# A change to a kernel

A Trainium2 kernel in raw Bass. Each change is traced through the code before it is run; then its result is given, and at the end why.

## The inputs

From the reference program:

~~~python
D_MODEL = 2048
BATCH = 1
SEQ = 512
DEPTH = 2
DEC_BATCH = 8
DEC_SEQ = 1
PAST_LEN = 2048
PAGE_SIZE = 128
N_EVEN = (DEPTH + 1) // 2
N_ODD = DEPTH // 2
BRANCH = D_MODEL // 2
HA = 4
DVA = BRANCH // HA
DKA = DVA // 2
GLA_RANK = 16
GLA_TAU = 16.0
GLA_CHUNK = 64
HB = 4
DVB = BRANCH // HB
DKB = DVB // 2
RET_CHUNK = 128
ROPE_BASE = 10000.0
HC = 8
DC = BRANCH // HC
SB_BLOCK = 128
SB_OFFSET_NEAR = 4.0
SB_OFFSET_FAR = 10.0
DG = 8
DGC = BRANCH // DG
D_CHUNK = 128
RMS_EPS = 1e-6
EVEN_SIZES = (HA * DKA, HA * DKA, HA * DVA, GLA_RANK, HA * DVA, HB * DKB, HB * DKB, HB * DVB, HB * DVB)
ODD_SIZES = (HC * DC, HC * DC, HC * DC, HC * DC, BRANCH, BRANCH, BRANCH)
W_EVEN = HA * DVA + HB * DVB
W_ODD = HC * DC + BRANCH
kernel_name = 'hybrid_gla_retnet_stickbreak_chunkmlp_step'
~~~

The reference program's inputs, by name, type and shape:

~~~text
x_prompt: float32 [1, 512, 2048]
x_sample: float32 [8, 1, 2048]
state_gla: float32 [1, 8, 4, 128, 256]
state_ret: float32 [1, 8, 4, 128, 256]
cache_k: float32 [1, 160, 128, 8, 128]
cache_v: float32 [1, 160, 128, 8, 128]
page_table: int32 [8, 16]
c_prompt: float32 [1, 2048]
c_sample: float32 [8, 2048]
e_norm_g: float32 [1, 2048]
e_w_ada: float32 [1, 2048, 6144]
e_b_ada: float32 [1, 6144]
e_w_in: float32 [1, 2048, 6160]
e_w_a2: float32 [1, 16, 512]
e_b_a: float32 [1, 512]
e_gla_norm_g: float32 [1, 1024]
e_ret_norm_g: float32 [1, 1024]
e_w_out: float32 [1, 2048, 2048]
o_norm_g: float32 [1, 2048]
o_w_ada: float32 [1, 2048, 6144]
o_b_ada: float32 [1, 6144]
o_w_in: float32 [1, 2048, 7168]
o_q_norm_g: float32 [1, 128]
o_k_norm_g: float32 [1, 128]
o_sb_offset: float32 [1, 8]
o_v_norm_g: float32 [1, 1024]
o_w_s: float32 [1, 8, 128, 128]
o_b_s: float32 [1, 8, 128]
o_w_out: float32 [1, 2048, 2048]
~~~

## The kernel

This version passes the check below. Parts that the changes do not touch are left out, as marked.

~~~python
from contextlib import ExitStack
import numpy as np
import concourse.bass as bass
from concourse import mybir
F32 = mybir.dt.float32
F32R = mybir.dt.float32r
I32 = mybir.dt.int32
ALU = mybir.AluOpType
ACT = mybir.ActivationFunctionType
P = 128
D = 2048
KC = D // P
T = 512
# ... lines 14 to 16 left out
NT = T // P
HEADS = 4
# ... lines 19 to 22 left out
HC = 8
# ... lines 24 to 28 left out
SB_OFF = {0: 0, 1: 512, 3: 896, 2: 1024}
SB_ALL = 1280
# ... lines 31 to 55 left out
def constants():
# ... lines 57 to 66 left out
        m, last = to_mid[:, n * CH], upto[:, n * CH + CH - 1]
# ... lines 68 to 74 left out
    pick = np.zeros((P, HC))
    for q in range(4):
        for e in range(2):
            pick[32 * q + 2 * q + e, 4 * e + q] = 1.0
    c["pick"] = pick
# ... lines 80 to 89 left out
    m, last = CH // 2, CH
    sm = np.zeros((HEADS, 32))
    for tile in range(NT):
# ... lines 93 to 97 left out
CHIP = ("ident", "cum_mid", "cum_small", "chunk_mask", "below", "from_key", "upto_t", "swap", "pick", "fold9")
def build(nc, a, o, cst):
    ctx = ExitStack()
    with ctx:
        def sb(name, shape, dt=F32):
            return ctx.enter_context(nc.sbuf_tensor(name, shape, dt))
        sems = {}
        def s(name):
            if name not in sems:
                sems[name] = ctx.enter_context(nc.semaphore(name))
            return sems[name]
# ... lines 109 to 118 left out
        cm = {k: sb("c_" + k, list(cst[k].shape)) for k in CHIP}
        ident = cm["ident"]
        ones = sb("ones", [P, P])
        mod = [sb("mod0", [P, 48, 9]), sb("mod1", [P, 48, 9])]
        cols = sb("cols", [P, 154])
        per_head = sb("per_head", [P, 3, HC])
# ... lines 125 to 127 left out
        def region(n):
            at = used[0]
            used[0] += n
            assert used[0] <= 16600, used[0]
            return arena[:, at:at + n]
        mrow = region(512)
        G = [region(N) for _ in range(6)]
        t0_at = used[0]
        tmp = [region(N) for _ in range(5)]
        base = used[0]
        la = region(NT * T).rearrange("p (t k) -> p t k", t=NT)
# ... lines 139 to 141 left out
        vtok = region(NT * 256).rearrange("p (t d) -> p t d", t=NT)
        ktok = region(NT * P).rearrange("p (t d) -> p t d", t=NT)
        carry = region(8 * 256).rearrange("p (n d) -> p n d", n=8)
        st = region(8 * 256).rearrange("p (n d) -> p n d", n=8)
        S = region(2 * 256).rearrange("p (n d) -> p n d", n=2)
        sdec = region(32)
        lah = region(512).rearrange("p (t k) -> p t k", t=NT)
        sct = region(512).rearrange("p (t k) -> p t k", t=NT)
# ... lines 150 to 152 left out
        def values(i, b):
            if not (isinstance(i, int) and i == 2 * HEADS - 1):
# ... lines 155 to 170 left out
        za = region(SB_ALL)
        ktok1 = region(512).rearrange("p (t d) -> p t d", t=NT)
        vtok1 = region(512).rearrange("p (t d) -> p t d", t=NT)
        vntok = tmp[2][:, 0:T].rearrange("p (t d) -> p t d", t=NT)
        wst = region(P)
# ... lines 176 to 178 left out
        brow = mrow
        qb = region(1024)
# ... lines 181 to 185 left out
        g01, g23, g45 = (arena[:, 512 + 2 * N * n:512 + 2 * N * n + 2 * N] for n in range(3))
        OS = region(64).rearrange("p (h b) -> p h b", h=HC)
        GS = region(64).rearrange("p (h b) -> p h b", h=HC)
        zs = [region(128), mod[0].rearrange("p c n -> p (c n)")[:, 248:376]]
# ... lines 190 to 195 stand in the diff
        ptab = sb("ptab", [1, NB * NPAGE], I32)
        yrow = arena[0:NB, base:base + D]
        yo = [arena[:, base + D + 512 * n:base + D + 512 * n + 512] for n in range(2)]
        pt = [ctx.enter_context(nc.psum_tensor(f"pt{n}", [P, 2, 512], F32)) for n in range(2)]
        m012 = ctx.enter_context(nc.psum_tensor("m012", [P, 1536], F32))
        m3 = ctx.enter_context(nc.psum_tensor("m3", [P, 512], F32))
        M = [m012[:, 512 * n:512 * n + 512] for n in range(3)] + [m3[:, :]]
# ... lines 203 to 221 left out
        def by_turn(i, turns, value):
            if isinstance(i, int):
# ... lines 224 to 228 left out
        def unit(name, i, u):
            sl = slot_of[place(name, i if isinstance(i, int) else 1, u)]
# ... lines 231 to 239 left out
        def before(name, i, u, turns):
# ... lines 241 to 243 left out
            js = [i] if isinstance(i, int) else range(*turns)
# ... lines 245 to 255 left out
        class Chain:
            def __init__(self, eng, name):
                self.eng, self.name, self.base, self.at, self.n = eng, name, 0, 0, 0
            def body(self, i, first, per):
                self.at, self.n = self.base + (i - first) * per, 0
            def end(self, iters, per):
                assert self.n == per, (self.name, self.n)
                self.base += iters * per
                self.at, self.n = self.base, 0
            def __call__(self, ins):
                ins.then_inc(s(self.name), 1)
                self.n += 1
                self.eng.wait_ge(s(self.name), self.at + self.n)
            def straight(self):
                self.base, self.at, self.n = self.base + self.n, self.base + self.n, 0
# ... lines 271 to 274 left out
        def _(sp):
# ... lines 276 to 279 left out
            def load(name, i, u, src, turns):
# ... lines 281 to 287 left out
                sp.dma_start(raw[:, sl, :].rearrange("p (c n) -> p c n", c=src.shape[1]), src)\
                    .then_inc(s(f"raw{sl}"), 16)
            def load_tile(name, i, u, hh, w, col, turns=None):
                load(name, i, u, w[:, 8 * hh:8 * hh + 8, bass.ds(col, P)], turns)
            def load_mod(name, i, u, n, w, col, turns=None):
                load(name, i, u, w[:, 2 * n:2 * n + 2, bass.ds(col, 512)], turns)
# ... lines 294 to 314 left out
            at = 0
            for name, k in (("e_norm_g", 16), ("o_norm_g", 16), ("e_gla_norm_g", 8), ("e_ret_norm_g", 8),
                            ("o_v_norm_g", 8), ("o_q_norm_g", 1), ("o_k_norm_g", 1)):
                first(rowb[at:at + k, :], a[name].rearrange("o (r c) -> (o r) c", c=P))
                at += k
# ... lines 320 to 328 left out
            for n, src in enumerate((a["o_sb_offset"][0, :], a["o_w_s"][0, :, 0, 0], a["o_b_s"][0, :, 0])):
                with nc.allow_non_contiguous_dma(reason="eight scalars"):
                    const(per_head[:, n, :], src.partition_broadcast(P))
# ... lines 332 to 432 left out
        def _(pe):
            def mm(out, lhsT, rhs, start=True, stop=True):
                return pe.matmul(out, lhsT, rhs, start=start, stop=stop, skip_group_check=True)
# ... lines 436 to 443 left out
            def tile_unit(name, i, u, hh, par, stage, mix=None, turn_=None, part=(0, 8), half=None):
                b = unit_ready(name, i, u)
                turn_ = hh if turn_ is None else turn_
                for k in range(*part):
                    c, at = 8 * hh + k, 8 * turn_ + k
                    if stage is not None:
                        pe.wait_ge(s("act_ready"), 16 * stage + at + 1)
# ... lines 451 to 518 left out
            def feature_sum(src, big, small_, done):
                mm(big, ones[:, :], src[:, 0:T])
                mm(small_, ones[:, :], src[:, T:N]).then_inc(s(done), 1)
# ... lines 522 to 541 left out
            def decay_gates():
# ... lines 543 to 545 left out
                for t in range(3):
                    last = mm(M[t], ra_rows[:, P * t:P * t + P], wa2)
# ... lines 548 to 550 left out
                mm(M[0], ra_rows[:, 3 * P:4 * P], wa2)
                for h in range(HEADS):
                    last = mm(M[1][:, 8 * h:8 * h + 8], wa2[:, P * h:P * h + P], ra_rows[:, T:N])
                last.then_inc(s("la_x"), 1)
                yield
            def first0(i, gla):
                pe.wait_ge(s("evac"), i * 6 + (T_L0 + 2))
                if isinstance(i, int) and i == 0:
# ... lines 559 to 562 left out
                for t in range(NT):
# ... lines 564 to 572 left out
                if gla:
                    pe.wait_ge(s("lah"), i + 1)
                    for t in range(NT):
                        mm(M[0][:, P * t:P * t + P], lah[:, t, :], cm["cum_mid"][:, :])
                        last = mm(M[1][:, 6 * t:6 * t + 6], lah[:, t, :], cm["cum_small"][:, :])
                    last.then_inc(s("cum"), 1)
                else:
                    mm(M[0], cm["swap"][:, :], G[2][:, 0:T])
                    mm(M[1], cm["swap"][:, :], G[3][:, 0:T])
                    mm(M[2][:, 0:8], cm["swap"][:, :], G[2][:, T:N])
                    mm(M[2][:, 8:16], cm["swap"][:, :], G[3][:, T:N]).then_inc(s("swapped"), 1)
# ... lines 584 to 587 left out
                for t in range(NT):
                    tr(M[0][:, P * t:P * t + P], G[3][:, P * t:P * t + P])
                for t in range(NT):
                    last = mm(M[2][:, P * t:P * t + P], G[3][:, P * t:P * t + P], G[2][:, P * t:P * t + P])
# ... lines 592 to 595 left out
            def key_values(i, half):
# ... lines 597 to 600 left out
                for n in range(4 * half, 4 * half + 4):
                    r = CH * (n % 2)
                    last = mm(M[n % 2][:, 128 * (n % 4 - n % 2):128 * (n % 4 - n % 2) + 256],
                              ktok[r:r + CH, n // 2, :], vtok[r:r + CH, n // 2, :])
                last.then_inc(s("kv"), 1)
            def rest0(i):
# ... lines 607 to 610 left out
                for e in range(2):
                    for q in range(4):
                        last = mm(M[2][32 * q:32 * q + 32, 256 * e:256 * e + 256], q32, st[:, 2 * q + e, :])
# ... lines 614 to 616 left out
                for t in range(NT):
                    mm(M[t // 2][:, 256 * (t % 2):256 * (t % 2) + 256], sct[:, t, :], vtok[:, t, :],
                       start=(t % 2 == 0), stop=False)
                for n in range(1, NCH):
                    r, t = CH * (n % 2), n // 2
                    last = mm(M[t // 2][r:r + CH, 256 * (t % 2):256 * (t % 2) + 256], G[2][:, CH * n:CH * n + CH],
# ... lines 623 to 628 left out
                for d in range(2):
                    for t in range(NT):
                        tr(M[d][:, P * t:P * t + P], rows[:, t, P * d:P * d + P])
                    for e in range(2):
                        last = mm(M[2][:, 8 * d + 4 * e:8 * d + 4 * e + 4], rows[:, 4 + e, P * d:P * d + P],
                                  cm["pick"][:, 4 * e:4 * e + 4])
# ... lines 635 to 646 left out
            rest = rest0(2 * HEADS - 1)
            l0(2 * HEADS - 1, last_passed(rest0(2 * HEADS - 2), first0(2 * HEADS - 1, False), rest), FINE)
            for u, part in ((0, (0, 4)), (0, (4, 8)), (1, (0, 4)), (1, (4, 8)),
# ... lines 650 to 654 left out
                if u == 0:
                    go_on(rest)
                if u == 1 and part[0] == 0:
                    finish(rest)
# ... lines 659 to 662 left out
            def l1a_mix():
                for n in range(L1A_STEPS):
                    for r in range(4):
                        if n == Q_SUM[r]:
                            pe.wait_ge(s("q_sq"), r + 1)
                            for t in range(2):
                                mm(M[t], ones[:, :], tmp[t][:, 0:T])
                                last = mm(M[2][:, 8 * t:8 * t + 8], ones[:, :], tmp[t][:, T:N])
# ... lines 671 to 675 left out
            mix = l1a_mix()
            for j in range(4):
                walk("l1a", j, L1A_ORDER, j * 4 + T_L1A, T_L1A % 2, stage=2 if j == 0 else None, mix=mix)
            finish(mix)
# ... lines 680 to 686 stand in the diff
                if k == 0:
                    pe.wait_ge(s("s_weight"), i + 1)
                for p in (2 * k, 2 * k + 1):
                    slot = value_slot(p)
                    pe.wait_ge(s(f"page{slot}"), value_loads(i, p) * 16)
                    for q in range(4):
                        last = mm(M[3][32 * q:32 * q + NB, 0:256], wv[:, 8 * p:8 * p + 8],
                                  pages[:, slot, 256 * q:256 * q + 256], start=(p == 0), stop=(p == NPAGE - 1))
                    last.then_inc(s("v_free"), 1)
# ... lines 696 to 708 stand in the diff
                    feature_sum(tmp[4], M[0], M[1][:, 0:8], "vd_ss")
                value_pages(i, 0)
                yield
                pe.wait_ge(s("k_sq"), i + 1)
                if first:
# ... lines 714 to 720 stand in the diff
                pe.wait_ge(s("vn"), i + 1)
                tr(M[2][0:NB, P:2 * P], tmp[2][:, T:N]).then_inc(s("p0"), 1)
                value_pages(i, 1)
                yield
                pe.wait_ge(s("evac"), i * 5 + (T_L1B + 2))
                pe.wait_ge(s("kn"), i + 1)
                for t in range(NT):
                    tr(M[0][:, P * t:P * t + P], G[0][:, P * t:P * t + P])
# ... lines 729 to 735 left out
                for b in range(NT):
                    mm(m012[:, SB_OFF[b]:SB_OFF[b] + T - P * b], G[0][:, P * b:P * b + P], tmp[1][:, P * b:T])
# ... lines 738 to 742 left out
                yield
                value_pages(i, 5)
                pe.wait_ge(s("rest"), i + 1)
                for b in range(NT):
# ... lines 747 to 755 stand in the diff
                yield
                value_pages(i, 7)
                pe.wait_ge(s("weight"), i + 1)
                for b in range(NT):
# ... lines 760 to 767 stand in the diff
                mix = mix1(i)
                walk("l1b", i, L1B_ORDER, i * 5 + T_L1B, (T_L1B + odd) % 2, mix=mix)
                finish(mix)
            l1b(0, 0)
# ... lines 772 to 775 left out
            def last_pick():
                pick(8)
                yield
            def transposed(j, t):
                pe.wait_ge(s("evac"), j * 2 + (T_OUT1 + t + 1))
                if not (isinstance(j, int) and j == 0):
# ... lines 782 to 784 left out
                for q in range(NT):
# ... lines 786 to 807 left out
        def _(act):
# ... lines 809 to 811 left out
            def hi(name, i, u):
# ... lines 813 to 815 left out
                if not (isinstance(n, int) and n < 2):
                    act.wait_ge(s("pe_tile"), n - 1)
                f(w_hi[:, tile_no(name, i if isinstance(i, int) else 0, u) % 2, :], raw[:, sl, :], ACT.Copy).then_inc(s("split_hi"), 1)
# ... lines 819 to 855 left out
            for t in range(NT):
# ... lines 857 to 893 left out
            def first0(i, gla):
                if gla:
                    f(lah, la[:, :, bass.ds(i * P, P)], ACT.Copy).then_inc(s("lah"), 1)
# ... lines 897 to 900 left out
                if gla:
# ... lines 902 to 905 left out
                    f(small[:, 24:32], sdec[:, bass.ds(i * NB, NB)], ACT.Copy).then_inc(s("decay"), 1)
# ... lines 907 to 910 left out
                f(ktok, M[0].rearrange("p (t d) -> p t d", t=NT), ACT.Copy).then_inc(s("ktok"), 1)
# ... lines 912 to 946 left out
            rest = rest0(2 * HEADS - 1)
# ... lines 948 to 1028 left out
            def mix1(i, odd):
# ... lines 1030 to 1048 left out
                else:
                    act.wait_ge(s("gated"), i)
# ... lines 1051 to 1060 left out
                f(vtok1, M[1].rearrange("p (t d) -> p t d", t=NT), ACT.Copy).then_inc(s("tok_a"), 1)
# ... lines 1062 to 1064 left out
                f(za, za, ACT.Ln, bias=1.0).then_inc(s("z_l"), 1)
# ... lines 1066 to 1082 left out
                f(za, z, ACT.Exp).then_inc(s("w_e"), 1)
# ... lines 1084 to 1102 left out
            act.wait_ge(s("g1_clamp"), HC)
            sigmoid(pair_c).then_inc(s("g1_sig"), 1)
            act.wait_ge(s("pe_tile"), tile_no("out1", 0, 0))
            for c in TAKE1:
                if c == TAKE1[0]:
                    act.wait_ge(s("gated"), HC - 1)
                if c == KC - 1:
                    act.wait_ge(s("gated"), HC)
# ... lines 1111 to 1113 left out
            act.wait_ge(s("kv_out"), 64 * HC)
# ... lines 1115 to 1137 left out
        def _(dve):
            step = Chain(dve, "dve_step")
            tt, ts_, stt, copy = dve.tensor_tensor, dve.tensor_scalar, dve.scalar_tensor_tensor, dve.tensor_copy
# ... lines 1141 to 1154 left out
            def mod_add(group, layer, col, bank):
                dve.wait_ge(s("mod_col"), group + 1)
                tt(mod[layer][:, bass.ds(col, 4), :], bank[:, 0:36].rearrange("p (j n) -> p j n", j=4),
                   cols[:, bass.ds(col + C_BADA[layer], 4)].unsqueeze(2).to_broadcast([P, 4, 9]),
                   ALU.add).then_inc(s("mod_read"), 1)
# ... lines 1160 to 1192 left out
            def norm(k, part):
# ... lines 1194 to 1201 left out
                tt(h4, h4, mod[k][:, cs, 1:9], ALU.add).then_inc(s("ns"), 1)
# ... lines 1203 to 1211 left out
                for c in range(4 * part, 4 * part + 4):
# ... lines 1213 to 1216 left out
                    stt(act_lo[:, c, 0:T], tmp[c % 4][:, 0:T], mod[k][:, c, 0:1],
                        act_hi[:, c, 0:T].bitcast(F32), ALU.add, ALU.subtract).then_inc(s("act_ready"), 1)
            def take(stage, c, at=None):
                dve.wait_ge(s("act_hi"), 16 * stage + (c if at is None else at) + 1)
# ... lines 1221 to 1223 left out
            dve.memset(ones[:, :], 1.0).then_inc(s("ones"), 1)
            dve.memset(M[2], 0.0)
            step(dve.memset(M[3], 0.0))
            dve.wait_ge(s("ones"), 1)
# ... lines 1228 to 1245 left out
            for c in range(KC):
# ... lines 1247 to 1249 left out
                else:
                    dve.wait_ge(s("x_acc"), c)
                    tt(tmp[4], tmp[4], tmp[2 + c % 2], ALU.add).then_inc(s("x_acc" if c < KC - 1 else "x_sq"), 1)
# ... lines 1253 to 1289 left out
            def evac0(i, mixing):
                def evac(k, x):
                    to = L0_TO[k]
# ... lines 1293 to 1304 left out
            def first0(i, gla):
# ... lines 1306 to 1314 left out
                else:
# ... lines 1316 to 1322 left out
                    tt(g23, g23, pair_a, ALU.add).then_inc(s("rotated"), 1)
                    dve.wait_ge(s("rotated"), i + (1 - HEADS))
                copy(q32[:, 0:NB], G[2][:, T:N])
                tt(G[2][:, 0:T], G[2][:, 0:T], up, ALU.mult)
                tt(G[3][:, 0:T], G[3][:, 0:T], down, ALU.mult).then_inc(s("qk"), 1)
                yield
                dve.wait_ge(s("st_in"), i * 16 + 16)
                step(tt(st, st, small[:, 24:32].unsqueeze(2).to_broadcast([P, NB, 256]), ALU.mult))
                yield
                dve.wait_ge(s("sc"), i + 1)
                stt(sct, M[2].rearrange("p (t k) -> p t k", t=NT), BIG,
                    cm["chunk_mask"][:, :].unsqueeze(1).to_broadcast([P, NT, P]), ALU.min, ALU.mult)\
                    .then_inc(s("sct"), 1)
                dve.wait_ge(s("vb_in"), 16 * 2 * HEADS + 32 if isinstance(i, int) and i == 2 * HEADS - 1
                            else i * 16 + 16)
                for b in range(NB):
                    stt(st[:, b, :], values(i, b), G[3][:, T + b:T + b + 1], st[:, b, :], ALU.mult, ALU.add)\
# ... lines 1340 to 1343 left out
            def state_steps(i, half):
                dve.wait_ge(s("kv"), i * 2 + (half + 1))
                for n in range(4 * half, 4 * half + 4):
                    at = 6 * (n // 2) + n % 2
                    kv = M[n % 2][:, 128 * (n % 4 - n % 2):128 * (n % 4 - n % 2) + 256]
                    if n == 0:
                        ts_(S[:, 0, :], kv, small[:, at + 4:at + 5], None, ALU.mult).then_inc(s("s_step"), 1)
                    else:
                        step(ts_(tmp[4][:, 0:256], kv, small[:, at + 4:at + 5], None, ALU.mult))
                        if n >= 2:
                            dve.wait_ge(s("carry"), i * 7 + (n - 1))
                        elif n == 1 and not (isinstance(i, int) and i == 0):
                            dve.wait_ge(s("s_out"), i * 16)
                        stt(S[:, n % 2, :], S[:, (n - 1) % 2, :], small[:, at + 2:at + 3], tmp[4][:, 0:256],
                            ALU.mult, ALU.add).then_inc(s("s_step"), 1)
                        dve.wait_ge(s("s_step"), i * 8 + (n + 1))
            def rest0(i):
                state_steps(i, 1)
                yield
                def squares(ts):
                    for t in ts:
                        sq = vtok[:, t, :] if t < 4 else pair_c[:, 256 * (t - 4):256 * (t - 3)]
                        last = dve.tensor_tensor_reduce(sq, rows[:, t, :], rows[:, t, :], 1.0, 0.0,
                                                        ALU.mult, ALU.add, rs[:, t:t + 1])
# ... lines 1368 to 1376 left out
                tt(rows, rows, rs.unsqueeze(2).to_broadcast([P, 6, 256]), ALU.mult).then_inc(s("o_n"), 1)
                yield
                dve.wait_ge(s("g_sig"), i + 1)
                tt(g45, g45, pair_c, ALU.mult).then_inc(s("g_done"), 1)
# ... lines 1381 to 1383 left out
                for d in range(2):
                    to = wide[:, bass.ds(i * 2 + d, 1), :].rearrange("p c n -> p (c n)")
                    by = cols[:, bass.ds(i * 2 + (C_MIX + d), 1)]
                    stt(to[:, T:N].rearrange("p (q e) -> p e q", e=2),
                        M[2][:, 8 * d:8 * d + 8].rearrange("p (e q) -> p e q", e=2), by,
                        G[4 + d][:, T:N].rearrange("p (q e) -> p e q", e=2), ALU.mult, ALU.mult)
                    stt(to[:, 0:T], M[d], by, G[4 + d][:, 0:T], ALU.mult, ALU.mult).then_inc(s("mixed"), 1)
# ... lines 1391 to 1400 left out
            with dve.Fori(2, HEADS) as i:
                step.body(i, 2, 8)
                l0(i, passed(rest0(i - 1), first0(i, True)), True, True)
            step.end(HEADS - 2, 8)
            l0(HEADS, passed(rest0(HEADS - 1), first0(HEADS, False)), True, False)
            step.straight()
            with dve.Fori(HEADS + 1, 2 * HEADS - 1) as i:
                step.body(i, HEADS + 1, 10)
                l0(i, passed(rest0(i - 1), first0(i, False)), True, False)
            step.end(HEADS - 2, 10)
            rest = rest0(2 * HEADS - 1)
            l0(2 * HEADS - 1, last_passed(rest0(2 * HEADS - 2), first0(2 * HEADS - 1, False), rest), True, False,
               (0, 1), FINE)
            step.straight()
            def residual(l, x, j, t, y):
# ... lines 1416 to 1418 left out
                gate = mod[l][:, bass.ds(j * 2 + (32 + t), 1), :].rearrange("p c n -> p (c n)")
                stt(y[:, 0:T], yt[:, 0:T], gate[:, 0:1], G[t][:, 0:T], ALU.mult, ALU.add)
                step(tt(yt[:, T:N], yt[:, T:N], gate[:, 1:9], ALU.mult))
                return tt(y[:, T:N], yt[:, T:N], G[t][:, T:N], ALU.add)
            def add_squares(j, t, first=False, last=False):
# ... lines 1424 to 1426 left out
                else:
                    dve.wait_ge(s("y_acc"), j * 2 + t)
                    tt(tmp[4], tmp[4], tmp[2 + t], ALU.add).then_inc(s("x_sq" if last else "y_acc"), 1)
# ... lines 1430 to 1437 left out
            def evac_out0(j):
                def evac(k, x):
                    dve.wait_ge(s("evac"), j * 2 + (T_OUT0 + k))
                    return residual(0, x, j, k, wide[:, bass.ds(j * 2 + k, 1), :].rearrange("p c n -> p (c n)"))
# ... lines 1442 to 1451 left out
            go_on(rest)
# ... lines 1453 to 1458 left out
            finish(rest)
# ... lines 1460 to 1468 left out
            with dve.Fori(1, 8) as j:
                step.body(j, 1, 4)
                out0(j)
            step.end(7, 4)
# ... lines 1473 to 1478 left out
            step.straight()
            def gelu_arg(y, x):
                step(ts_(y, y, 0.044715, 1.0, ALU.mult, ALU.add))
                step(stt(y, y, GELU, x, ALU.mult, ALU.mult))
# ... lines 1483 to 1489 stand in the diff
                    kpage = pages[:, slot, P * h:P * h + P]
                    last = dve.tensor_tensor_reduce(kpage, kpage, qb[:, P * h:P * h + P], 1.0, 0.0,
                                                    ALU.mult, ALU.add, to[:, 8 * p + h:8 * p + h + 1])
                last.then_inc(s("k_free"), 1)
            def key_pages(b, k, to):
                for p in (2 * k, 2 * k + 1):
                    key_page(b, p, to)
            def pair(r):
                return g23 if r % 2 else g01
            def value_gate(r, k):
# ... lines 1500 to 1503 left out
                if k == 1:
                    dve.wait_ge(s("vd_sig"), r + 1)
                    tt(g, g, pair_b, ALU.mult).then_inc(s("vd_g"), 1)
                    dve.wait_ge(s("vd_g"), r + 1)
                    step(copy(wide[:, 2 * r + 8:2 * r + 10, :].rearrange("p c n -> p (c n)"), g))
                if k == 3:
                    dve.wait_ge(s("vd_g2"), r + 1)
                    step(tt(tmp[4], tmp[4], tmp[2], ALU.add))
                    tt(tmp[4], tmp[4], tmp[3], ALU.add).then_inc(s("vd_sq"), 1)
                    dve.wait_ge(s("vd_sq"), r + 1)
            def l1a_mix():
                for n in range(L1A_STEPS):
# ... lines 1516 to 1523 left out
                    if n == Q_SUM[3] + 1:
                        copy(qcol.rearrange("p (b h) -> p h b", b=NB), wide[:, 0:HC, T:N]).then_inc(s("q_col"), 1)
# ... lines 1526 to 1534 left out
            def masks(x):
                for off in (0, 512, 896, 1024):
                    last = tt(x[:, off:off + P], x[:, off:off + P], cm["below"][:, :], ALU.mult)
                return last
            def rows_kept(n):
                dve.wait_ge(s("v_free"), n * 16)
                copy(orow, M[3][:, 0:256]).then_inc(s("orow"), 1)
# ... lines 1542 to 1548 stand in the diff
                tt(G[2], G[2], tmp[3], ALU.mult)
                step(tt(G[3], G[3], tmp[4], ALU.mult))
                step(tt(G[4], G[4], G[3], ALU.mult))
                step(ts_(tmp[2][:, T:N], tmp[2][:, T:N], per_head[:, 1, bass.ds(hd, 1)],
                         per_head[:, 2, bass.ds(hd, 1)], ALU.mult, ALU.add))
                to = wide[:, bass.ds(hd + 8, 1), :].rearrange("p c n -> p (c n)")
# ... lines 1555 to 1561 stand in the diff
                first = isinstance(i, int) and i == 0
                zi, zn = zs[odd], zs[1 - odd]
                def keys(at):
                    if at in KEYS_AT and not last:
                        key_pages(i + 1, KEYS_AT.index(at), zn)
                def v_normed():
                    stt(tmp[2], wide[:, bass.ds(i + 8, 1), :].rearrange("p c n -> p (c n)"),
                        cols[:, bass.ds(i + C_VN, 1)], G[5], ALU.mult, ALU.mult).then_inc(s("vn"), 1)
                zv = zi.rearrange("p (g h) -> p g h", h=HC)
                dve.wait_ge(s("k_free"), i * 16 + 16)
                step(stt(zv, zv, SCALE, per_head[:, 0:1, :].to_broadcast([P, NPAGE, HC]), ALU.mult, ALU.add))
                stt(zsa, zi, -1.0, zi, ALU.mult, ALU.max).then_inc(s("zs_abs"), 1)
                if first:
                    value_gate(3, 1)
# ... lines 1576 to 1583 stand in the diff
                tt(later[:, 0:112], zsa[:, 8:120], zsa[:, 16:128], ALU.add)
                step(copy(later[:, 112:120], zsa[:, 120:128]))
                for d in (2, 4):
                    step(tt(later[:, 0:120 - 8 * d], later[:, 0:120 - 8 * d], later[:, 8 * d:120], ALU.add))
                tt(later[:, 0:56], later[:, 0:56], later[:, 64:120], ALU.add).then_inc(s("s_later"), 1)
                keys(1)
                yield
                dve.wait_ge(s("s_sum"), i + 1)
                tt(zi, zi, M[3][:, 256:384], ALU.subtract).then_inc(s("s_lw"), 1)
                if first:
                    value_gate(3, 3)
                else:
                    gate(i)
# ... lines 1597 to 1602 stand in the diff
                yield
                if first:
                    dve.wait_ge(s("rv"), 1)
                    v_normed()
                else:
# ... lines 1608 to 1610 left out
                tt(wst, M[2][:, 0:P], cm["upto_t"][:, :], ALU.mult)
# ... lines 1612 to 1614 left out
                keys(4)
                yield
                dve.wait_ge(s("p1"), i + 1)
                copy(vntok, M[2].rearrange("p (t d) -> p t d", t=NT)).then_inc(s("tok_v"), 1)
                keys(5)
                yield
                dve.wait_ge(s("z"), i + 1)
                step(ts_(z, m012[:, 0:SB_ALL], SCALE, per_head[:, 0, bass.ds(i, 1)], ALU.mult, ALU.add))
                step(masks(z))
# ... lines 1624 to 1633 stand in the diff
                gelu_arg(tmp[0], G[4]).then_inc(s("u_u"), 1)
                yield
                dve.wait_ge(s("between"), i + 1)
                tt(z, z, m012[:, 0:SB_ALL], ALU.subtract).then_inc(s("lw"), 1)
                keys(9)
                dve.wait_ge(s("w_e"), i + 1)
                masks(za).then_inc(s("weight"), 1)
                yield
                dve.wait_ge(s("u_sig"), i + 1)
                tt(G[4], G[4], tmp[0], ALU.mult)
# ... lines 1644 to 1646 left out
                keys(10)
                yield
            def l1b(i, odd, last=False):
                mix = mix1(i, odd, last)
                walk("l1b", i, L1B_ORDER, None, mix=mix)
                finish(mix)
# ... lines 1653 to 1662 stand in the diff
            for n, c in enumerate(TAKE1):
                if n == 4:
                    gate(HC)
                if c == 0:
                    rows_picked(8)
                    dve.wait_ge(s("mixed1"), HC)
                    tt(wide[:, 0:HC, T:N], OS, GS, ALU.mult).then_inc(s("mixed1_all"), 1)
                take(3, c, n)
            step.straight()
            def row(j, t):
                dve.wait_ge(s("y1_t"), j * 2 + (t + 1))
                copy(yrow[:, bass.ds(j * 256 + P * t, P)], M[2 + t][0:NB, 0:P]).then_inc(s("ys"), 1)
# ... lines 1675 to 1693 left out
            with dve.Fori(1, 7) as j:
                step.body(j, 1, 4)
                out1(j)
            step.end(6, 4)
            out1(7, ahead=())
            row(7, 1)
        def layer1_pages(pool):
# ... lines 1701 to 1704 left out
            def key_page(b, p):
                first = isinstance(b, int) and b == 0
                page = pool.value_load(ptab[0:1, bass.ds(b * NPAGE + p, 1)], min_val=0, max_val=NPOOL - 1)
                if p >= 2 or not first:
                    pool.wait_ge(s("k_free"), b * 16 + (p - 1))
                    pool.sem_inc(s("pool_waited"), 1)
                pool.dma_start(pages[:, key_slot(p), :], ck[bass.ds(page, 1)].rearrange("n s d -> (n s) d"))\
                    .then_inc(s(f"page{key_slot(p)}"), 16)
            def queries(b):
                pool.dma_start(qb, q_dram[bass.ds(b, 1), :].rearrange("b n -> (b n)").partition_broadcast(P))\
                    .then_inc(s("qb"), 16)
            def head_weights(h):
                if not (isinstance(h, int) and h == 0):
# ... lines 1718 to 1738 stand in the diff
            pool.wait_ge(s("xt_a"), KC)
            pool.wait_ge(s("xt_s"), KC)
            with pool.Fori(1, 9) as g:
                pool.wait_ge(s("split_lo"), g + 2)
                pool.sem_inc(s("pool_waited"), 1)
                pool.dma_start(xt_dram[:, bass.ds(g * 2 - 2, 2), :], wide[:, bass.ds(g * 2 - 2, 2), :])\
# ... lines 1745 to 1747 left out
            def mix0(i, gla, states):
                if not (isinstance(i, int) and i == 0):
                    pool.wait_ge(s("st_out"), i * 16)
                    pool.sem_inc(s("pool_waited"), 1)
                    pool.wait_ge(s("os"), i)
                pool.dma_start(st[:, :, :], a[states][0, :, bass.ds(i if gla else i - HEADS, 1)]
                               .rearrange("b h k v -> k b (h v)")).then_inc(s("st_in"), 16)
                if not gla:
                    pool.wait_ge(s("mixed"), i * 2)
                    pool.sem_inc(s("pool_waited"), 1)
                    pool.dma_start(decays, a["ret"][bass.ds(i - HEADS, 1)].rearrange("h p n -> p (h n)"))\
                        .then_inc(s("ret_in"), 16)
                pool.wait_ge(s("srow0"), i + 1)
                pool.sem_inc(s("pool_waited"), 1)
                pool.dma_start(v_dram, srow0).then_inc(s("v_out"), 16)
                pool.wait_ge(s("v_out"), i * 16 + 16)
                pool.sem_inc(s("pool_waited"), 1)
                v_row = v_dram.rearrange("b n -> (b n)")
                pieces = ((0, 4), (4, 7), (7, 8)) if isinstance(i, int) and i == 2 * HEADS - 1 else ((0, 8),)
                for b0, b1 in pieces:
                    to, n = values(i, b0), 256 * (b1 - b0)
                    pool.dma_start(bass.AP(to.tensor, to.offset, [list(to.ap[0]), [1, n]]),
                                   v_row[256 * b0:256 * b1].partition_broadcast(P)).then_inc(s("vb_in"), 16)
                for n in range(1, NCH):
                    pool.wait_ge(s("s_step"), i * 8 + n)
                    pool.sem_inc(s("pool_waited"), 1)
# ... lines 1774 to 1777 left out
                pool.sem_inc(s("pool_waited"), 1)
                kind = "gla" if gla else "ret"
                h = i if gla else i - HEADS
                pool.dma_start(a[kind + "_prompt_out"][0, 0, bass.ds(h, 1)].rearrange("h k v -> k (h v)"),
                               S[:, 1, :]).then_inc(s("s_out"), 16)
                pool.wait_ge(s("st_step"), i * 8 + 8)
                pool.sem_inc(s("pool_waited"), 1)
                pool.dma_start(a[kind + "_sample_out"][0, :, bass.ds(h, 1)].rearrange("b h k v -> k b (h v)"),
# ... lines 1786 to 1795 left out
            with pool.Fori(0, 8) as j:
                for t in range(2):
                    pool.wait_ge(s("evac"), j * 2 + (T_OUT0 + t - 1))
                    pool.sem_inc(s("pool_waited"), 1)
                    pool.dma_start(G[t], xt_dram[:, bass.ds(j * 2 + t, 1), :].rearrange("p c n -> p (c n)"))\
# ... lines 1801 to 1805 left out
            def fetch_x(j, t):
                pool.wait_ge(s("evac"), j * 2 + (T_OUT1 + t - 1))
                pool.sem_inc(s("pool_waited"), 1)
                pool.dma_start(G[t], x1_dram[:, bass.ds(j * 2 + t, 1), :].rearrange("p c n -> p (c n)"))\
                    .then_inc(s(f"xj{t}"), 16)
            def store_y(j, t):
                pool.wait_ge(s("yo"), j * 2 + (t + 1))
                pool.sem_inc(s("pool_waited"), 1)
                pool.dma_start(a["y_prompt_out"][0].rearrange("(q p) n -> p q n", p=P)
                               [:, :, bass.ds(j * 256 + P * t, P)],
                               yo[t].rearrange("p (q n) -> p q n", q=NT)).then_inc(s(f"y_out{t}"), 16)
# ... lines 1817 to 1832 left out
_INS = ["x_prompt", "x_sample", "state_gla", "state_ret", "cache_k", "cache_v", "page_table",
        "c_prompt", "c_sample", "e_norm_g", "e_w_ada", "e_b_ada", "e_w_in", "e_w_a2", "e_b_a",
        "e_gla_norm_g", "e_ret_norm_g", "e_w_out", "o_norm_g", "o_w_ada", "o_b_ada", "o_w_in",
        "o_q_norm_g", "o_k_norm_g", "o_sb_offset", "o_v_norm_g", "o_w_s", "o_b_s", "o_w_out"]
_OUTS = [("y_prompt", (1, T, D)), ("y_sample", (NB, 1, D)),
         ("gla_prompt", (1, 1, HEADS, P, 256)), ("gla_sample", (1, NB, HEADS, P, 256)),
         ("ret_prompt", (1, 1, HEADS, P, 256)), ("ret_sample", (1, NB, HEADS, P, 256)),
         ("k_prompt", (1, 1, T, HC, P)), ("v_prompt", (1, 1, T, HC, P)),
         ("k_sample", (1, NB, 1, HC, P)), ("v_sample", (1, NB, 1, HC, P)), ("chunk_v", (1, NB, 1, BR))]
def kernel(**inputs):
# ... lines 1843 to 1847 left out
    for name in _INS:
        x = np.ascontiguousarray(inputs[name])
        arrays["in_" + name] = x
        a[name] = nc.dram_tensor("in_" + name, x.shape, mybir.dt.from_np(x.dtype), kind="ExternalInput").ap()
    c_aps = {}
    for name, x in cst.items():
        arrays["const_" + name] = x
        c_aps[name] = nc.dram_tensor("const_" + name, x.shape, F32, kind="ExternalInput").ap()
    a["ret"], a["rope"] = c_aps["ret"], c_aps["rope"]
    for name, shape in _OUTS:
        a[name + "_out"] = nc.dram_tensor("out_" + name, shape, F32, kind="ExternalOutput").ap()
# ... lines 1859 to 1861 left out
~~~

## The check

Each version is built for the chip and then run in the instruction-level simulator with its race detector on. The run must end, and the outputs must be finite and agree with the reference within bounds. A version can fail by a data race, a semaphore race, a deadlock, NaN or inf, wrong values, a read of memory that it has not written, or a refusal by the build. The simulator fills memory that was never written with NaN and refuses most reads of bytes that still belong to an earlier tile.

## Change 1, to the kernel above

~~~diff
--- before.py
+++ after.py
@@ -190,6 +190,7 @@
         zsa = region(128)
         qcol, qrow = za[:, 0:64], za[0:64, 64:64 + P]
         orow = z[:, 0:256]
+        above = tmp[1][:, 0:384]
         eps = sb("eps", [P, 1])
         vla = carry.rearrange("p n d -> p (n d)")
         sda = S[:, 0, 0:32]
@@ -680,7 +681,7 @@
             def pick(n):
                 pe.wait_ge(s("orow"), n)
                 for e in range(2):
-                    last = mm(M[3][:, 384 + 4 * e:388 + 4 * e], orow[:, P * e:P * e + P],
+                    last = mm(M[2][:, 384 + 4 * e:388 + 4 * e], orow[:, P * e:P * e + P],
                               cm["pick"][:, 4 * e:4 * e + 4])
                 last.then_inc(s("picked"), 1)
             def value_pages(i, k):
@@ -696,13 +697,13 @@
             def mix1(i):
                 first = isinstance(i, int) and i == 0
                 yield
-                if not first:
-                    pick(i)
                 yield
                 pe.wait_ge(s("s_rest"), i + 1)
                 mm(M[3][:, 256:384], cm["from_key"][:, :], zsa, start=True, stop=False)
                 pe.wait_ge(s("s_later"), i + 1)
                 mm(M[3][:, 256:376], ones[:, :], later, start=False, stop=True).then_inc(s("s_sum"), 1)
+                if not first:
+                    pick(i)
                 yield
                 if first:
                     pe.wait_ge(s("vd_sq"), 4)
@@ -714,7 +715,7 @@
                     pe.wait_ge(s("rv"), 1)
                 else:
                     pe.wait_ge(s("gated"), i)
-                pe.wait_ge(s("ws_in"), i * 32 + 32)
+                pe.wait_ge(s("ws_in"), i * 16 + 16)
                 mm(M[0], ones[:, :], tmp[0][:, 0:T])
                 mm(M[1][:, 0:8], ones[:, :], tmp[0][:, T:N])
                 tr(M[2][:, 0:P], ws)
@@ -747,9 +748,9 @@
                     off = SB_OFF[b]
                     last = mm(m012[:, off:off + T - P * b], cm["from_key"][:, :], za[:, off:off + T - P * b],
                               start=True, stop=(b == 3))
-                    for l in range(b + 1, NT):
-                        last = mm(m012[:, off + P * (l - b):off + T - P * b], ones[:, :],
-                                  za[:, SB_OFF[l]:SB_OFF[l] + T - P * l], start=False, stop=(l == 3))
+                    for at, x in (((P, za[:, 512:640]), (2 * P, above[:, 128:384])),
+                                  ((P, za[:, 1024:1152]), (2 * P, above[:, 0:128])), ((P, za[:, 896:1024]),), ())[b]:
+                        last = mm(m012[:, off + at:off + at + x.shape[1]], ones[:, :], x, start=False, stop=True)
                 last.then_inc(s("between"), 1)
                 yield
                 value_pages(i, 6)
@@ -760,8 +761,7 @@
                     mm(M[0][:, P * b:T], vtok1[:, b, :], za[:, SB_OFF[b]:SB_OFF[b] + T - P * b],
                        start=(b == 0), stop=(b == 3))
                 for t in range(NT):
-                    mm(M[1][:, P * t:P * t + P], vntok[:, t, :], wst, start=True, stop=False)
-                    last = mm(M[1][:, P * t:P * t + P], ones[0:1, :], brow[0:1, 0:P], start=False, stop=True)
+                    last = mm(M[1][:, P * t:P * t + P], vntok[:, t, :], wst)
                 last.then_inc(s("oc"), 1)
                 yield
             def l1b(i, odd):
@@ -1483,7 +1483,7 @@
                 return ts_(y, y, -40.0, None, ALU.max)
             def key_page(b, p, to):
                 if p == 0:
-                    dve.wait_ge(s("qb"), b * 16 + 16)
+                    dve.wait_ge(s("qb"), 16 if isinstance(b, int) and b == 0 else b * 32)
                 slot = key_slot(p)
                 dve.wait_ge(s(f"page{slot}"), b * 128 + 16 * (p // 2 + 1))
                 for h in range(HC):
@@ -1542,7 +1542,7 @@
             def rows_picked(n):
                 dve.wait_ge(s("picked"), n)
                 copy(OS[:, :, bass.ds(n - 1, 1)].rearrange("p (q e) b -> p e (q b)", e=2),
-                     M[3][:, 384:384 + HC].rearrange("p (e q) -> p e q", e=2)).then_inc(s("mixed1"), 1)
+                     M[2][:, 384:384 + HC].rearrange("p (e q) -> p e q", e=2)).then_inc(s("mixed1"), 1)
             def gate(n):
                 hd = n - 1
                 dve.wait_ge(s("g1_sig"), n)
@@ -1555,7 +1555,10 @@
                 copy(GS[:, bass.ds(hd, 1), :].rearrange("p c n -> p (c n)"), G[2][:, T:N])
                 tt(to[:, T:N], G[4][:, T:N], tmp[2][:, T:N], ALU.mult)
                 dve.wait_ge(s("oc"), n)
-                tt(to[:, 0:T], G[4][:, 0:T], M[1], ALU.mult)
+                dve.wait_ge(s("qb"), 32 * HC if isinstance(n, int) and n == HC else n * 32 + 16)
+                step(tt(tmp[3][:, 0:T].rearrange("p (t k) -> p t k", t=NT), M[1].rearrange("p (t k) -> p t k", t=NT),
+                        brow[:, 0:P].unsqueeze(1).to_broadcast([P, NT, P]), ALU.add))
+                tt(to[:, 0:T], G[4][:, 0:T], tmp[3][:, 0:T], ALU.mult)
                 tt(wide[:, bass.ds(hd, 1), 0:T].rearrange("p c n -> p (c n)"), G[2][:, 0:T], M[0], ALU.mult)\
                     .then_inc(s("gated"), 1)
             def mix1(i, odd, last=False):
@@ -1576,8 +1579,6 @@
                 else:
                     rows_kept(i)
                 yield
-                if not first:
-                    rows_picked(i)
                 dve.wait_ge(s("zs_l"), i + 1)
                 stt(zsa, zi, 0.0, zsa, ALU.max, ALU.add).then_inc(s("s_rest"), 1)
                 dve.wait_ge(s("s_rest"), i + 1)
@@ -1597,6 +1598,7 @@
                 yield
                 copy(tmp[1], wide[:, bass.ds(i, 1), :].rearrange("p c n -> p (c n)"))
                 if not first:
+                    rows_picked(i)
                     dve.wait_ge(s("gated"), i)
                     v_normed()
                 keys(3)
@@ -1624,10 +1626,13 @@
                 stt(za, z, -1.0, z, ALU.mult, ALU.max).then_inc(s("z_abs"), 1)
                 copy(srow[0:NB, 0:2 * P], M[2][0:NB, 256:512]).then_inc(s("srow"), 1)
                 yield
-                keys(7)
                 dve.wait_ge(s("z_l"), i + 1)
                 step(stt(za, z, 0.0, za, ALU.max, ALU.add))
-                masks(za).then_inc(s("rest"), 1)
+                step(masks(za))
+                tt(above[:, 128:256], za[:, 640:768], za[:, 1024:1152], ALU.add)
+                step(tt(above[:, 0:128], za[:, 1152:1280], za[:, 896:1024], ALU.add))
+                tt(above[:, 256:384], za[:, 768:896], above[:, 0:128], ALU.add).then_inc(s("rest"), 1)
+                keys(7)
                 yield
                 keys(8)
                 dve.wait_ge(s("u_x2"), i + 1)
@@ -1653,10 +1658,10 @@
             l1b(0, 0)
             step.straight()
             with dve.Fori(0, 3) as n:
-                step.body(n, 0, 24)
+                step.body(n, 0, 30)
                 l1b(n * 2 + 1, 1)
                 l1b(n * 2 + 2, 0)
-            step.end(3, 24)
+            step.end(3, 30)
             l1b(7, 1, True)
             rows_kept(8)
             dve.wait_ge(s("pe_tile"), tile_no("out1", 0, 0))
@@ -1718,21 +1723,36 @@
                     pool.wait_ge(s("oc"), h)
                     pool.sem_inc(s("pool_waited"), 1)
                 pool.dma_start(ws, a["o_w_s"][0, bass.ds(h, 1)].rearrange("g t s -> t (g s)")).then_inc(s("ws_in"), 16)
-                pool.dma_start(brow[0:1, 0:P], a["o_b_s"][0, bass.ds(h, 1)]).then_inc(s("ws_in"), 16)
+            def head_bias(h):
+                if not (isinstance(h, int) and h == 0):
+                    pool.wait_ge(s("gated"), h)
+                    pool.sem_inc(s("pool_waited"), 1)
+                if not (isinstance(h, int) and h == HC - 1):
+                    pool.wait_ge(s("qb"), h * 32 + 32)
+                    pool.sem_inc(s("pool_waited"), 1)
+                pool.dma_start(brow[:, 0:P], a["o_b_s"][0, bass.ds(h, 1), :].rearrange("b n -> (b n)")
+                               .partition_broadcast(P)).then_inc(s("qb"), 16)
             def sample_keys(b):
                 for p in range(NPAGE):
                     key_page(b, p)
                     if p == 1:
                         if isinstance(b, int) and b == 0:
                             pool.wait_ge(s("q_out"), 16)
+                        if not (isinstance(b, int) and b < 2):
+                            pool.wait_ge(s("qb"), b * 32 - 16)
+                            pool.sem_inc(s("pool_waited"), 1)
                         queries(b)
                         if not (isinstance(b, int) and b == 0):
                             head_weights(b - 1)
+                    if p == 3 and not (isinstance(b, int) and b == 0):
+                        head_bias(b - 1)
             sample_keys(0)
             sample_keys(1)
             with pool.Fori(2, NB) as b:
                 sample_keys(b)
             head_weights(HC - 1)
+            pool.wait_ge(s("qb"), 32 * HC - 16)
+            head_bias(HC - 1)
         @block.gpsimd
         def _(pool):
             pool.dma_start(ptab[:, :], a["page_table"].rearrange("(o b) p -> o (b p)", o=1)).then_inc(s("ptab"), 16)
~~~

### Trace

1. Hunks in order.
- `above = tmp[1][:, 0:384]`: new SBUF alias.
- PE `pick`: output moves from `M[3][:, 384:392]` to `M[2][:, 384:392]`.
- PE `mix1`: `pick(i)` moves behind the `s_sum` matmuls.
- PE `ws_in` wait: 16 per head.
- PE `between` sums: read `za` slices and `above`, write `m012`.
- PE `M[1]`: the bias matmul on `brow` is removed.
- DVE `key_page`: `qb` wait becomes 16 or `b * 32`.
- DVE `rows_picked`: reads `M[2]`.
- DVE `gate`: waits `qb`, adds `brow` to `M[1]` into `tmp[3]`, one more `step`.
- DVE `mix1`: `rows_picked(i)` moves behind `gate(i)`.
- DVE `mix1`: builds `above`, two more `step`s, `rest` moves, `keys(7)` moves later.
- Chain count 24 to 30.
- Pool: `head_bias` broadcasts into `brow[:, 0:P]` on `qb`; new waits on `qb` and `gated`.

2. Chain count. Each `l1b` with i ≥ 1 gains `step(tt(tmp[3]...))`, `step(masks(za))` and `step(tt(above[:, 0:128]...))`. Two calls per trip give 24 + 6 = 30, which `step.end(3, 30)` asserts.

3. `qb` values. Can a wait be met by the wrong DMA?
- `queries(0)` gives 16. `queries(1)` follows `k_free >= 16`, raised only after the DVE passed `qb >= 16`; it gives 32.
- `head_bias(0)` waits 32, gives 48. `queries(2)` waits 2·32−16 = 48, gives 64. `head_bias(1)` waits 64, gives 80.
- `queries(7)` waits 208, gives 224. `head_bias(6)` waits 224, gives 240. The tail waits 240 and `head_bias(7)` gives 256.
- DVE `key_page` needs 32, 64, ..., 224; `gate` needs 48, ..., 240, then 256.
Only one DMA is ever in flight on `qb`, and each DVE value is the end of the DMA it needs. `ws_in` now gets one DMA per head, so `i * 16 + 16` matches.

4. Deadlock through `head_bias`? `head_bias(h)` stands after page 3 of sample h+1 and waits `gated >= h`. DVE `mix1(h)` has eight printed `keys` calls (1, 3, 4, 5, 7, 8, 9, 10) for 16 pages; `KEYS_AT` is left out. Only `keys(1)` precedes `gate(h)`, so it needs at most pages 0 and 1, issued before. Pages 2 and 3 wait `k_free` b·16+1 and +2, which `keys(1)` raises. `gate(h)` needs bias h−1, issued one sample earlier. No cycle forms.

5. `brow` and `tmp[3]`. The DMA writes all 128 partitions before `gate` passes its `qb` wait. The next write waits `gated >= h`, raised after the stepped read. The add has one PSUM input, within the limit of one for VectorE, and adds b[k] at column 128t+k as the removed matmul did. The earlier read `tt(G[2], G[2], tmp[3], ...)` is followed by three `step`s, and the product reads `tmp[3]` after the new `step`. Other users of `mrow` and the next writer of `tmp[3]` are left out. The removed matmul carried `oc`; it now sits on the last `vntok` matmul, and the Trainium skill, "PSUM — Partial Sum Buffer", states that matmuls complete in program order.

6. `above` arithmetic. With `SB_OFF` 0, 512, 1024, 896 for b = 0..3:
- b=0: query block 1 needs `za[512:640]`. Block 2 needs `za[640:768] + za[1024:1152]` = `above[128:256]`. Block 3 needs `za[768:896] + za[1152:1280] + za[896:1024]` = `above[256:384]`.
- b=1: block 2 needs `za[1024:1152]`, block 3 needs `above[0:128]`.
- b=2: block 3 needs `za[896:1024]`.
All match the tuple. Outputs: b=0 columns 128..512 (bank 0), b=1 640..896 (bank 1), b=2 1152..1280 (bank 2). b=3 restarts bank 1 only after b=1 has finished accumulating, so the written-bits hold.

7. `above` ordering. `tmp[1]` held the queries, read by the score matmuls; the DVE passes `wait_ge(s("z"), i + 1)` first (the increment is left out). `above[0:128]` is read after its `step`, and `rest` rides on the last add, which the PE waits for. The next `copy(tmp[1], ...)` comes after `wait_ge(s("between"), i + 1)`. Each byte of 0:384 is written before the PE reads it.

8. `pick` writing bank `M[2]`: earlier readers. The printed DVE reads of head i−1 (among them the `srow` copy and `m012[:, 0:SB_ALL]`) precede `s_later >= i + 1`, which the PE passes before `pick(i)`. The `orow` wait that left the earlier stage guarded `M[3]` against `rows_kept`; `s_rest` follows `rows_kept` on the DVE queue and now covers it.

9. `rows_picked` reading bank `M[2]`: is the next PE write held back? Run i = 1.
- DVE: `gate(1)` raises `gated` to 1; yield; `copy(tmp[1], ...)`; `rows_picked(1)` reads `M[2][:, 384:392]` on 128 partitions and raises `mixed1`; `v_normed()` raises `vn` to 2.
- PE: waits `k_sq >= 2`, `gated >= 1`, `ws_in >= 32`; two matmuls; `tr(M[2][:, 0:P], ws)`; only then `pe.wait_ge(s("vn"), i + 1)`.
`gated` fires before the read is issued. `ws_in` depends on `oc` of head 0. `value_pages(1, 0)` waits `s_weight`, page loads and nothing named after the read. No printed PE line waits on `mixed1`. The `vn` wait would cover the read but stands one instruction too late. The producer of `k_sq` and the unit waits inside `walk` are left out.
The transpose writes columns 0:128 and the copy reads 384:392, but `M[2]` is 512 fp32, one bank, and both span all four quadrants. The Trainium skill, "PSUM — Partial Sum Buffer", warns that a TensorE write and a VectorE read of one bank and quadrant collide even at disjoint columns. On the printed lines the pair is unordered for i = 1 through 7.

10. The tail. `pick(8)` waits `orow >= 8`, after the `lw` read of bank 2. `transposed(0, 0)` waits `evac >= T_OUT1 + 1`, which the DVE reaches after the `TAKE1` loop holding `rows_picked(8)`. That use of `M[2]` is guarded.

11. Weighing. Counts, semaphore values, operand legality and arithmetic all close, so a refusal, a hang or wrong values are not expected. The one open fault is step 9: a missing edge between the DVE read in `rows_picked(i)` and `tr(M[2][:, 0:P], ws)`, first met at head 1 and repeated in every later head of the loop. A left-out wait in `walk` or behind `k_sq` could order the two by chance, which leaves real room for a pass. The forecast is a PSUM bank conflict on `M[2]`, reported as a data race.

Verdict before the run: it fails with a data race (chance of passing: 36 in 100).

### Result

The version failed with a data race.

~~~text
PsumBankConflict: PSUM bank conflict (core 0): PE WRITE(m012) and the earlier DVE READ(m012) both use PSUM bank 6, partitions 0-31, and nothing orders them: the earlier instruction is DVE instruction #1598 and engine PE is only synchronized with DVE instructions through #1595.
Prior Instruction I-16061 : DVE TensorCopy out=[dt.float32@arena_set:R[DVE_tmp_16066][[16600, 128], [8, 2], [16, 4]]] in=[dt.float32@m012_set+1408:[[1536, 128], [1, 8]]]  update:S[mixed1]++1
Current Instruction I-9365 :  PE Matmult out=[dt.float32@m012_set+1024:[[1536, 128], [1, 128]]] in=[dt.float32@c_ident_set:[[128, 128], [1, 128]], dt.float32@arena_set+9944:[[16600, 128], [1, 128]]] start_tensor_calc=True stop_tensor_calc=True is_transpose=True tile_size=(128, 128) tile_position=(0, 0) 
Prior Instruction Traceback:
  File
~~~

## Trying a fix

Step 9 found this fault: PE I-9365 is `tr(M[2][:, 0:P], ws)` at `m012` 1024, DVE #1598 is the `rows_picked` copy at 1408, and PE knows DVE only through #1595. PE needs a wait on `mixed1` before the transpose; the read's own increment supplies it.

~~~diff
--- before.py
+++ after.py
@@ -716,4 +716,5 @@
                 else:
                     pe.wait_ge(s("gated"), i)
+                    pe.wait_ge(s("mixed1"), i)
                 pe.wait_ge(s("ws_in"), i * 16 + 16)
                 mm(M[0], ones[:, :], tmp[0][:, 0:T])
~~~

`rows_picked(i)` raises `mixed1` to i, so the new wait orders its read before the transpose for heads 1 through 7. It should not deadlock: `pick(i)` precedes it on PE, and the DVE reaches `v_normed()` right after that copy without needing the transpose. No Chain count or space changes. The remaining risk is a second fault behind left-out users of `tmp[3]`, `mrow` or bank `M[2]`. A pass is more likely than not. Chance of passing: 77 in 100.

The patched version passed the check.

The pass confirms that a wait on `mixed1` cures the fault and keeps the change; the patched version was not run on a chip. The wait also holds back the two `ones` matmuls on `M[0]` and `M[1]`, which do not touch the bank, so their overlap with the copy is given up. It could stand directly before `tr(M[2][:, 0:P], ws)`. The change's other hunks passed only together, so none is proven alone.

## Why change 1 failed

The rule comes from the Trainium skill, "PSUM — Partial Sum Buffer": a TensorE write and a VectorE read of one bank and quadrant collide even at disjoint columns. Before the change the copy read `M[3]` and stood ahead of `s_rest`, which the PE awaits before it next writes that bank. A chip would be harmed whenever the two overlap in time: status 1004, and mostly wrong data for the reader (not run).

The trace in hindsight. Step 9 decided it, with the read, the write, the shared bank and the late `vn` wait. The message settles the doubt of steps 9 and 11: neither `k_sq` nor a wait inside `walk` orders the pair. The patched version adds only one wait, so its pass supports, in the simulator, the steps that rested on left-out lines: step 4 (`KEYS_AT`), step 5 (users of `mrow` and `tmp[3]`), step 7 (the increment of `z`) and step 10 (`evac` after the `TAKE1` loop). The message does not name the head; head 1 is likely.

To carry over. When a change moves a PSUM result into another bank or moves its VectorE or ScalarE read later, list every TensorE write to that bank and quadrant, whatever its columns. Check that something that orders the write behind the read, such as a wait on a semaphore raised by the read, or by a later compute instruction of its engine, stands before the first such write that follows the read, not after that write.
